# A change to a kernel

A Trainium2 kernel in raw Bass. Each change is traced through the code before it is run; then its result is given, and at the end why.

## The inputs

From the reference program:

~~~python
D_MODEL = 2048
BATCH = 1
SEQ = 256
DEPTH = 1
A_HEADS = 16
A_KV_HEADS = 4
A_HEAD_DIM = 64
A_GROUP = A_HEADS // A_KV_HEADS
WINDOW = 128
A_BLOCK = 128
A_Q_WIDTH = A_HEADS * A_HEAD_DIM
A_KV_WIDTH = A_KV_HEADS * A_HEAD_DIM
N_BUCKETS = 32
MAX_DISTANCE = 128
B_HEADS = 4
B_KEY_DIM = 128
B_VAL_DIM = 256
B_QK_WIDTH = B_HEADS * B_KEY_DIM
B_V_WIDTH = B_HEADS * B_VAL_DIM
B_GATE_RANK = 16
B_GATE_TAU = 16.0
B_CHUNK = 64
D_FF = -(-(8 * D_MODEL) // (3 * 256)) * 256
EPS = 1e-6
NEG_INF = -1e30
IN_SPLITS = (A_Q_WIDTH, A_KV_WIDTH, A_KV_WIDTH,
             B_QK_WIDTH, B_QK_WIDTH, B_V_WIDTH, B_GATE_RANK, B_V_WIDTH,
             D_MODEL, D_MODEL)
IN_WIDTH = sum(IN_SPLITS)
CHUNK = 64
Q_BLOCK = 128
CONV_WIDTH = 1024
CONV_K = 3
MLA_HEADS = 16
Q_LORA = 512
KV_LORA = 512
QK_NOPE = 128
QK_ROPE = 64
V_HEAD = 128
MLA_WIDTH = MLA_HEADS * V_HEAD
ROPE_THETA = 10000.0
MEM_TOKENS = 256
MEM_HEADS = 4
MEM_HEAD_DIM = 256
MEM_WIDTH = MEM_HEADS * MEM_HEAD_DIM
def setup_inputs(seed=0):
    out = dict(first_inputs(seed))
    for name, value in second_inputs(seed + 1).items():
        if name != "x":
            out[name + "_2"] = value
    return out
def setup_inputs(seed=0):
    import zlib
    import numpy as np
    out = dict(_drawn_inputs(seed))
    spreads = {}
    factors = {'norm_mix_g': 3.198,
     'sinks': 20.586,
     'b_gate': 3.283,
     'gla_norm_g': 7.158,
     'norm_ffn_g': 3.615,
     'norm_g_2': 4.453,
     'mla_q_norm_g_2': 39.067,
     'mla_kv_norm_g_2': 45.684,
     'mla_qn_nope_g_2': 40.134,
     'mla_qn_rope_g_2': 56.894,
     'mla_kn_nope_g_2': 42.416,
     'mla_kn_rope_g_2': 60.505,
     'mem_norm_g_2': 36.856,
     'mem_qn_g_2': 38.818,
     'mem_kn_g_2': 44.351}
    for name, (base, spread) in spreads.items():
        noise = np.random.default_rng([zlib.crc32(name.encode()), seed]).standard_normal(out[name].shape)
        drawn = base * np.exp(spread * noise) if base else spread * noise
        out[name] = __import__('jax').numpy.asarray(drawn.astype(out[name].dtype))
    for name, factor in factors.items():
        out[name] = (out[name] * factor).astype(out[name].dtype)
    return out
~~~

## The kernel

This version passes the check below. Parts that the changes do not touch are left out, as marked.

~~~python
from contextlib import ExitStack, contextmanager
import numpy as np
import concourse.bass as bass
from concourse import mybir
ALU = mybir.AluOpType
ACT = mybir.ActivationFunctionType
AX = mybir.AxisListType
F32 = mybir.dt.float32
F32R = mybir.dt.float32r
I32 = mybir.dt.int32
P = 128
S = 256
T = S // P
D = 2048
KT = D // P
CW = 512
NEG = -1e30
EPS = 1e-6
AH, AKV, AD = 16, 4, 64
AG = AH // AKV
BH, BK, BV = 4, 128, 256
# ... lines 22 to 46 left out
GAINS = (("norm_mix_g", 16), ("norm_ffn_g", 16), ("norm_g_2", 16), ("mem_norm_g_2", 16), ("mla_q_norm_g_2", 4),
# ... lines 48 to 55 left out
GRAN = 1024
RAW, SPL = 8, 4
BIASW = 384
BCOPY = 16
def shape_constants():
# ... lines 61 to 71 left out
    at, cols, o = {}, [], 0
    for name, a in parts.items():
        a = np.asarray(a, np.float32)
        at[name] = (o, a.shape[1])
# ... lines 76 to 89 left out
class Count:
    def __init__(self):
        self.n, self.i, self.stride = 0, None, 0
    def at(self, k=0):
        v = self.n + k
        return v if self.i is None else v + self.i * self.stride
    def next(self, by=1):
        self.n += by
        return self.at()
    def rounds(self, size, k=0):
        v = (self.n + k) // size
        return v if self.i is None else v + self.i * (self.stride // size)
    def slot(self, size, k=0):
        assert self.stride % size == 0
        return (self.n + k) % size
@contextmanager
def engine_loop(eng, n, counts):
    starts = {c: c.n for c in counts}
    with eng.Fori(0, n) as i:
        for c, by in counts.items():
            c.i, c.stride = i, by
        yield i
        for c, by in counts.items():
            assert c.n - starts[c] == by, (c.n - starts[c], by)
    for c, by in counts.items():
        c.i, c.stride, c.n = None, 0, starts[c] + n * by
# ... lines 116 to 118 left out
    eng.wait_ge(sem, value)
class Chunk:
    def __init__(self, name, x, x0, kts, per, w, weight, col, step=0):
        self.name, self.x, self.x0, self.kts, self.per, self.w = name, x, x0, kts, per, w
        self.stacked = name in STACKED
# ... lines 124 to 129 stand in the diff
    def pairs(name, x, x0, kts, weight, col, n=D // CW):
        return (name, n // 2, [Chunk(name, x, x0, kts, 2, CW, weight, col + k * CW, 2 * CW) for k in range(2)])
    out = []
    out += [one("qa", "A", 0, KT, "w_in", C1["qa"]), one("qa", "A", 0, KT, "w_in", C1["qa"] + CW)]
    out += [one("kva", "A", 0, KT, "w_in", C1["ka"])]
    out += [one("qb", "A", 0, KT, "w_in", C1["qb"]), one("kb", "A", 0, KT, "w_in", C1["kb"])]
    out += [one("vb", "A", 0, KT, "w_in", C1["vb"] + k * CW) for k in range(2)]
    out += [one("ob", "A", 0, KT, "w_in", C1["ob"] + k * CW) for k in range(2)]
    out += [one("glow", "A", 0, KT, "w_in", C1["glow"], w=RANK, per=16)]
    for ks in ((0, 1, 2), (3,)):
        out += [one("gate_a", "A", 0, KT, "w_in", C1["ga"] + k * CW) for k in ks]
        out += [one("proj_a", "B", 0, 8, "w_proj_a", k * CW) for k in ks]
# ... lines 142 to 180 left out
def build(nc, ap, out, scratch):
    SEG = segments()
    ALL = [(c, k) for _, n, cs in SEG for k in range(n) for c in cs]
    with ExitStack() as ctx:
        def sb(name, shape, dt=F32):
            return ctx.enter_context(nc.sbuf_tensor(name, shape, dt))
        def sem(name):
            return ctx.enter_context(nc.semaphore(name))
        raw = sb("raw", [P, RAW, GRAN])
        w_hi = sb("w_hi", [P, SPL, GRAN], F32R)
        w_lo = sb("w_lo", [P, SPL, GRAN], F32R)
        w_hi32 = w_hi[:].bitcast(F32)
        XH = {n: sb(f"x_hi_{n}", [P, KT, S], F32R) for n in "AB"}
        XL = {n: sb(f"x_lo_{n}", [P, KT, S], F32R) for n in "AB"}
        xres = sb("xres", [P, T, D])
        stage = sb("stage", [P, 4, CW])
        work = sb("work", [P, 2048])
        etmp = sb("etmp", [P, T, CW])
# ... lines 199 to 205 left out
        sm = sb("sm", [P, 128])
# ... lines 207 to 209 left out
        ident = con("ident")
# ... lines 211 to 231 left out
        gtmp = work[:, 0:1024].rearrange("p (t n) -> p t n", t=T)
        bias_row = work[0:AH, 0:BIASW]
        onehot = work[0:NB, 512:512 + BIASW]
        rel_b = work[0:NB, 1024:1024 + AH]
        bmask = work[0:AH, 1536:1536 + BIASW]
# ... lines 237 to 242 stand in the diff
        mem_scores, mem_probs = area(38, 2), area(40, 2)
        memv = area(44, 8).rearrange("p (t n) -> p t n", t=T)
        cgt = area(0, 4).rearrange("p (t n) -> p t n", t=T)
        bgt = area(4, 4).rearrange("p (t n) -> p t n", t=T)
        vT = arena[:, 8 * 256:8 * 256 + 4 * (S + 2)].rearrange("p (k s) -> p k s", k=4)
        cvT = work[:, 0:1024], area(40, 4)
# ... lines 249 to 253 left out
        rot = work[:, 12 * DN:12 * DN + 256].rearrange("p (k h n) -> p k h n", k=4, h=2)
# ... lines 255 to 268 left out
        ezs = area(32, 4).rearrange("p (t n) -> p t n", t=T)
        eq_squares = area(0, 4).rearrange("p (t n) -> p t n", t=T)
        eqT = area(36, 2).rearrange("p (k s) -> p k s", k=2)
        grow_first, grow = arena[0:GAINS[0][1], 0:P], arena[0:NG - GAINS[0][1], P:2 * P]
        x_squared = area(24, 16).rearrange("p (k t n) -> p k t n", k=4, t=T)
# ... lines 274 to 280 stand in the diff
            return x[:, k] if len(x.shape) == 4 else x[:, :, k * CW:(k + 1) * CW]
        acc = [ctx.enter_context(nc.psum_tensor(f"acc{i}", [P, T, 512], F32)) for i in range(2)]
        bankt = ctx.enter_context(nc.psum_tensor("banks", [P, 4, 512], F32))
        landed = [sem(f"landed{i}") for i in range(RAW)]
        hi_done, lo_done = sem("hi_done"), sem("lo_done")
        w_used = sem("w_used")
        acc_free = [sem("acc_free0"), sem("acc_free1")]
        unit_src, unit_done, unit_free = sem("unit_src"), sem("unit_done"), sem("unit_free")
        act_req, act_done = sem("act_req"), sem("act_done")
        step = sem("step")
# ... lines 291 to 308 left out
        def _(sp):
            def x_quarter(k):
                sp.dma_start(cols(xres, k), cols(ap["x"].rearrange("(t p) n -> p t n", p=P), k)).then_inc(x_in[k], 16)
            def constants():
# ... lines 313 to 320 left out
                sp.dma_start(sinks[:], ap["sinks"].rearrange("(a n) -> a n", a=1).to_broadcast([P, AH])).then_inc(small_in, 16)
                sp.dma_start(rope_g[:, 0, :], ap["mla_qn_rope_g_2"].rearrange("(a n) -> a n", a=1).to_broadcast([P, DR])).then_inc(small_in, 16)
                sp.dma_start(rope_g[:, 1, :], ap["mla_kn_rope_g_2"].rearrange("(a n) -> a n", a=1).to_broadcast([P, DR])).then_inc(small_in, 16)
# ... lines 324 to 326 left out
            G = Count()
            for name, n, chunks in SEG:
# ... lines 329 to 348 left out
                if name == "kva":
                    sp.wait_ge(b_ready, 16)
                    for q in range(0, P, BCOPY):
                        shifted = bass.AP(scratch.tensor, P - 1 - q, [[BIASW, BCOPY], [P * (BIASW + 1), AH], [1, 2 * P]])
                        sp.dma_start(bias_t[q:q + BCOPY], shifted).then_inc(b_ready, 16)
            for k in range(3):
                sp.wait_ge(out_ready, k + 1)
                sp.dma_start(out.rearrange("(t p) n -> p t n", p=P)[:, :, k * CW:(k + 1) * CW],
                             xres[:, :, k * CW:(k + 1) * CW]).then_inc(stored, 16)
            for t in range(T):
                sp.wait_ge(out_ready, 4 + t)
                sp.dma_start(out[t * P:(t + 1) * P, 3 * CW:], xres[:, t, 3 * CW:]).then_inc(stored, 16)
            sp.wait_ge(stored, 16 * 5)
        @block.tensor
# ... lines 363 to 369 stand in the diff
                hi = w_hi[:, s, 0:per * w].rearrange("p (k n) -> p k n", k=per)
                lo = w_lo[:, s, 0:per * w].rearrange("p (k n) -> p k n", k=per)
                for k in range(per):
                    kt = g * per + k
                    for t in range(T):
                        xh = XH[c.x][:, c.x0 + kt, t * P:(t + 1) * P]
                        xl = XL[c.x][:, c.x0 + kt, t * P:(t + 1) * P]
                        o = acc[bank][:, t, 0:w]
                        mm(o, xh, hi[:, k, :], start=(kt == first_k), stop=False)
                        mm(o, xh, lo[:, k, :], start=False, stop=False)
                        last = mm(o, xl, hi[:, k, :], start=False, stop=(kt == (last_k or c.kts) - 1))
                last.then_inc(w_used, 1)
                G.n += 1
            def stacked(c):
                w = c.w
                o = acc[C.slot(2)][:, 0, 0:S]
                for g in range(c.grans):
                    pe.wait_ge(lo_done, G.at(1))
# ... lines 388 to 392 left out
                    last.then_inc(w_used, 1)
# ... lines 394 to 413 left out
            def one(name):
                chunk(next(c for c in singles if c.name == name))
# ... lines 416 to 438 left out
            def unit(fill, taken=False):
                pe.wait_ge(unit_src, U.at(1))
                if taken:
                    pe.wait_ge(unit_free, U.at())
                need(pe, unit_free, U.at(-3))
                u = U.slot(4)
                last = fill(bankt[:, u, :], stage[:, u, :])
                last.then_inc(unit_done, 1)
                U.n += 1
            def tr(o, i):
                return pe.transpose(o, i, ident[0:i.shape[0], 0:i.shape[0]])
            def turn_pair(b, s):
# ... lines 451 to 458 left out
            def next_one(name):
                return next(c for c in singles if c.name == name)
# ... lines 461 to 568 left out
            for h in range(BH):
# ... lines 570 to 582 left out
                def read_out(bk, s, h=h):
                    for t in range(T):
                        mm(bk[:, t * BV:(t + 1) * BV], att[:, t, :], vb[:, t, h * BV:(h + 1) * BV], start=(t == 0), stop=False,
                           skip_group_check=True)
# ... lines 587 to 597 left out
                unit(turn_pair)
            for nm in ("gate_a", "proj_a"):
                one(nm)
            run("gate_b")
            activations()
            product_and_turn("proj_b", merged1, "w_out")
            n, chunks = next((n, cc) for nm, n, cc in SEG if nm == "ffn_up")
# ... lines 605 to 622 stand in the diff
                need(pe, acc_free[C.slot(2)], C.rounds(2))
                for g in range(c.grans):
                    if g == at:
                        unit(turn_pair)
                        unit(turn_pair)
                    granule(c, g, C.slot(2))
# ... lines 629 to 635 stand in the diff
            FS = Count()
            def down_step(o, k, s, quarters, first, last):
                for t in range(T):
                    xh, xl = XH["B"][:, k, t * P:(t + 1) * P], XL["B"][:, k, t * P:(t + 1) * P]
                    for q in quarters:
                        hi, lo = w_hi[:, s, q * CW:(q + 1) * CW], w_lo[:, s, q * CW:(q + 1) * CW]
                        mm(o[q][t], xh, hi, start=first, stop=False)
                        mm(o[q][t], xh, lo, start=False, stop=False)
                        ins = mm(o[q][t], xl, hi, start=False, stop=last)
                return ins
            def down_pass(o, part):
                for j in range(FG):
# ... lines 648 to 653 left out
                    for k in range(2 if part and end else 4):
                        pe.wait_ge(lo_done, G.at(1))
                        down_step(o, b + k, G.slot(SPL), (0, 1), j == 0 and k == 0, end and k == 3).then_inc(w_used, 1)
                        G.n += 1
                if part:
                    pe.wait_ge(lo_done, G.at(2))
                    down_step(o, b + 2, G.slot(SPL), (0,), False, False)
                    down_step(o, b + 3, G.slot(SPL, 1), (0,), False, True).then_inc(part_done, 1)
                    for k in (2, 3):
                        down_step(o, b + k, G.slot(SPL), (1,), False, k == 3).then_inc(w_used, 1)
# ... lines 664 to 765 left out
            def mla_pair(ks, uq, ukv, *others, turn=False):
# ... lines 767 to 785 left out
                for h, t, o in sorted(both, key=lambda b: b[0]):
                    mm(o, qnT[:, h, t * P:(t + 1) * P], knT[:, h, 0:(t + 1) * P], start=(t == 0), stop=False,
                       skip_group_check=True)
                for h, t, o in both:
                    rows = slice(h * DR, (h + 1) * DR)
                    last = mm(o, qrT[rows, t * P:(t + 1) * P], krT[rows, 0:(t + 1) * P], start=False, stop=(t == T - 1),
                              skip_group_check=True)
# ... lines 793 to 827 left out
            first = c.grans - 2
# ... lines 829 to 832 left out
            for t in range(T):
                for g in range(2):
                    hi, lo = (w[:, G.slot(SPL, g), :].rearrange("p (k n) -> p k n", k=c.per) for w in (w_hi, w_lo))
                    for k in range(c.per):
                        kt = (first + g) * c.per + k
                        xh, xl = XH[c.x][:, kt, t * P:(t + 1) * P], XL[c.x][:, kt, t * P:(t + 1) * P]
# ... lines 839 to 843 left out
        class Walk:
# ... lines 845 to 848 left out
            def split_next(self, most=SPL):
                if self.next:
                    self.ahead(self.head(self.next - 1, None) - self.part)
                if self.next < len(ALL):
                    self.next, self.part = self.next + 1, 0
                    self.ahead(self.head(self.next - 1, most))
                else:
                    self.next += 1
# ... lines 857 to 868 left out
            def more(self):
                self.ahead(min(2, self.head(self.next - 1, None) - self.part))
            def background(self, n, begun=True, lead=0):
                first = self.next - 1 if begun else self.next
# ... lines 873 to 902 left out
            def bank(self, k=0):
                return bankt[:, self.U.slot(4, k), :]
            def slot(self, k=0):
                return stage[:, self.U.slot(4, k), :]
        @block.scalar
        def _(act):
# ... lines 909 to 914 left out
            def split(c):
# ... lines 916 to 918 left out
                if c.stacked:
                    hi = w_hi[:, s, 0:2 * n].rearrange("p (k d n) -> p k d n", d=2, n=c.w)[:, :, 0, :]
# ... lines 921 to 948 left out
            def skip_units(n):
                W.U.n += n
# ... lines 951 to 960 left out
            def evac_tanh(c):
                act.wait_ge(act_req, W.R.at(1))
                half_tanh(etmp[:], c).then_inc(act_done, 1)
# ... lines 964 to 966 left out
            def done_chunk(c=None):
                W.C.n += 1
                W.E.n += (c or ALL[W.next - 2][0]).grans
# ... lines 970 to 973 left out
            def gated(*into):
                for dst in into or (None,):
                    W.split_next()
                    if dst is None:
                        evac_tanh(ALL[W.next - 2][0])
                    else:
                        evac_gate(dst, ALL[W.next - 2][0])
                    done_chunk()
                    W.more()
            def softmax(heads, width, x=work):
                for h in range(heads):
                    act.wait_ge(act_req, W.R.at(1))
                    w, o = width(h)
                    act.activation(x[:, o:o + w], x[:, o:o + w], ACT.Exp, bias=sm[:, 16 + h:17 + h],
                                          accum_out=sm[:, 24 + h:25 + h]).then_inc(act_done, 1)
# ... lines 989 to 1016 left out
            act.dma_start(copies, bias_row.unsqueeze(1).to_broadcast([AH, BCOPY, BIASW])).then_inc(b_ready, 16)
# ... lines 1018 to 1026 left out
            for g in range(AKV):
                for b in range(T):
# ... lines 1029 to 1032 left out
                    act.wait_ge(act_req, W.R.at(1))
                    act.activation(sm[:, 32:36], sm[:, 28:32], ACT.Exp).then_inc(act_done, 1)
# ... lines 1035 to 1037 left out
                    if (g, b) == (AKV - 1, T - 1):
                        for k in range(2):
                            act.dma_start(w_up[k * RANK:(k + 1) * RANK, :], ap["w_gate_up"]).then_inc(gla_in, 16)
                        act.dma_start(b_gate, ap["b_gate"].rearrange("(a n) -> a n", a=1).to_broadcast([P, BH * BK])).then_inc(gla_in, 16)
                        act.dma_start(gla_g, ap["gla_norm_g"].rearrange("(a n) -> a n", a=1).to_broadcast([P, BV])).then_inc(gla_in, 16)
# ... lines 1043 to 1046 left out
                    act.wait_ge(act_req, W.R.at(1))
                    act.activation(XH["B"][:, 2 * g:2 * g + 2, b * P:(b + 1) * P],
                                   W.bank()[:, 0:S].rearrange("p (k s) -> p k s", k=2), ACT.Copy).then_inc(act_done, 1)
# ... lines 1050 to 1052 left out
            for t in range(T):
                act.wait_ge(act_req, W.R.at(1 + t))
                act.activation(gtmp[:, t, :], gtmp[:, t, :], ACT.Exp, scale=-1.0).then_inc(astep, 1)
            for t in range(T):
                act.wait_ge(astep, A.next())
                act.activation(gtmp[:, t, :], gtmp[:, t, :], ACT.Ln, bias=1.0).then_inc(act_done, 1)
                W.R.next()
            skip_units(T)
            for t in range(T):
                W.back(2)
                act.wait_ge(unit_done, W.U.at(1))
                act.wait_ge(act_req, W.R.at(1))
                act.activation(gtmp[:, 0, :], W.bank(), ACT.Exp, scale=1.0 / TAU)
                act.activation(gtmp[:, 1, :], W.bank(), ACT.Exp, scale=-1.0 / TAU).then_inc(act_done, 1)
# ... lines 1067 to 1069 left out
                act.wait_ge(act_req, W.R.at(1))
                act.activation(gtmp[:, 0, :], W.bank(), ACT.Exp, scale=1.0 / TAU).then_inc(act_done, 1)
# ... lines 1072 to 1077 left out
            act.wait_ge(act_req, W.R.at(1))
            act.activation(dec[:, 0:16], W.bank()[:, 0:16], ACT.Exp, scale=1.0 / TAU).then_inc(act_done, 1)
            W.R.next()
            skip_units(1)
            for h in range(BH):
                W.back(3)
                W.back(3)
                skip_units(3)
                act.wait_ge(unit_done, W.U.at(1))
                act.activation(etmp[:, 0, :], W.bank(), ACT.Square).then_inc(squares_done, 1)
                skip_units(1)
                if h == BH - 1:
                    W.ahead(2)
                split_unit("B", 8 + 2 * h)
            W.back_end()
            gated(cols(merged1, 3))
            plain()
            gated(*(cols(side1, k) for k in range(4)))
# ... lines 1096 to 1123 stand in the diff
            skip_units(2)
            plain()
            def hidden_split(j):
                act.wait_ge(act_req, W.R.at(1))
                if j == FG + 4:
                    act.dma_start(fin_g, ap["norm_final_g"].rearrange("(a n) -> a n", a=1).to_broadcast([P, D])).then_inc(fin_in, 16)
                b, o = 4 * (j % 2), 4 * (j % FG)
                for k in range(4):
                    ins = act.activation(XH["B"][:, b + k, :], ffT[:, o + k, :], ACT.Copy)
                ins.then_inc(act_done, 1)
# ... lines 1134 to 1161 left out
            for h2 in range(2):
                gated()
                W.split_next(SPL - 1)
                act.wait_ge(w_used, W.E.at(this().grans))
                act.activation(eq_squares, acc[W.C.slot(2)][:], ACT.Square).then_inc(squares_done, 1)
# ... lines 1167 to 1169 left out
                for hh in range(2):
# ... lines 1171 to 1178 left out
                    act.wait_ge(act_req, W.R.at(1))
# ... lines 1180 to 1183 left out
                    ins.then_inc(act_done, 1)
# ... lines 1185 to 1192 left out
            def conv_split(h):
                for p in range(2):
                    act.wait_ge(act_req, W.R.at(1))
                    kt = 4 * h + 2 * p
                    act.activation(XH["B"][:, kt:kt + 2, :].rearrange("p k s -> p (k s)"), cvT[h][:, p * 512:(p + 1) * 512],
                                   ACT.Copy).then_inc(act_done, 1)
# ... lines 1199 to 1230 left out
            def evac_unit(dst, n, scale=1.0):
                act.wait_ge(unit_done, W.U.at(1))
                act.activation(dst, W.bank()[:, 0:n], ACT.Copy, scale=scale).then_inc(unit_free, 1)
                W.U.n += 1
            def mla_pair(i, pr):
                uq, ukv = mla_cc[(0, 3, 7, 10)[pr]:][:2]
                W.background(1 + pr % 2, False, 2)
                act.wait_ge(w_used, W.E.next(uq.grans))
# ... lines 1239 to 1247 left out
                act.wait_ge(w_used, W.E.next(ukv.grans))
# ... lines 1249 to 1286 left out
        def _(dve):
# ... lines 1288 to 1290 left out
            SRC, REQ, SQ = Count(), Count(), Count()
# ... lines 1292 to 1308 left out
            TT, TS, STT, CP = dve.tensor_tensor, dve.tensor_scalar, dve.scalar_tensor_tensor, dve.tensor_copy
# ... lines 1310 to 1362 left out
            def ask_high():
                dve.sem_inc(act_req, 1)
                REQ.n += 1
            def low_part(dst, kt, gain=None, asked=False):
# ... lines 1367 to 1371 left out
                hi, lo = XH[dst], XL[dst]
# ... lines 1373 to 1436 left out
            def take_silu(dst, c=None):
                if c is None:
                    W.split_next()
                    c = this()
                a = ask_tanh(c)
                W.more()
                STT(dst, etmp[:], 1.0, a[:], ALU.add, ALU.mult).then_inc(acc_free[W.C.slot(2, -1)], 1)
                dve.wait_ge(acc_free[W.C.slot(2, -1)], W.C.rounds(2, 1))
# ... lines 1445 to 1469 left out
            def take(c):
# ... lines 1471 to 1473 left out
                into = places.pop(0)
# ... lines 1475 to 1503 left out
            first = GAINS[0][1]
# ... lines 1505 to 1592 left out
            for g in range(AKV):
                for b in range(T):
# ... lines 1595 to 1637 left out
                    more = 1 if (g, b) == (AKV - 1, T - 1) else 3
                    dve.sem_inc(unit_src, more)
# ... lines 1640 to 1650 left out
                    dve.wait_ge(act_done, W.R.next())
                    half = [x["B"][:, 2 * g:2 * g + 2, b * P:(b + 1) * P] for x in (XL, XH)]
                    TT(half[0], W.bank()[:, 0:S].rearrange("p (k s) -> p k s", k=2), half[1].bitcast(F32), ALU.subtract).then_inc(unit_free, 1)
# ... lines 1654 to 1659 left out
            for t in range(T):
                dve.wait_ge(unit_done, W.U.at(1))
                z = etmp[:, t, :]
                STT(z, W.bank(), r_one[:, t:t + 1], b_gate, ALU.mult, ALU.add).then_inc(unit_free, 1)
                dve.wait_ge(unit_free, W.U.next())
                TS(loga[:, t, :], z, 0.0, None, ALU.min).then_inc(step, 1)
                dve.wait_ge(step, V.next())
                STT(gtmp[:, t, :], loga[:, t, :], -2.0, z, ALU.mult, ALU.add).then_inc(step, 1)
                dve.wait_ge(step, V.next())
                dve.sem_inc(act_req, 1)
                REQ.n += 1
            for t in range(T):
                dve.wait_ge(act_done, W.R.next())
# ... lines 1673 to 1677 left out
            for t in range(T):
# ... lines 1679 to 1683 left out
                dve.sem_inc(act_req, 1)
                REQ.n += 1
                dve.wait_ge(act_done, W.R.next())
                STT(qb[:, t, :], qb[:, t, :], float(BK) ** -0.5, gtmp[:, 0, :], ALU.mult, ALU.mult).then_inc(unit_free, 1)
# ... lines 1688 to 1692 left out
                dve.sem_inc(act_req, 1)
                REQ.n += 1
                dve.wait_ge(act_done, W.R.next())
# ... lines 1696 to 1702 left out
                for dst in (qdT, kdT):
                    dve.wait_ge(unit_done, W.U.at(1))
                    CP(dst[:, :, t * P:(t + 1) * P], W.bank().rearrange("p (h s) -> p h s", h=BH)).then_inc(unit_free, 1)
# ... lines 1706 to 1710 left out
            dve.sem_inc(act_req, 1)
            REQ.n += 1
            dve.wait_ge(act_done, W.R.next())
# ... lines 1714 to 1720 left out
            for h in range(BH):
# ... lines 1722 to 1732 left out
                CP(state[:, 0, :], even[:, 0:BV]).then_inc(step, 1)
                dve.wait_ge(step, V.next())
                dve.wait_ge(unit_done, W.U.at(2))
                STT(state[:, 1, :], state[:, 0, :], dec[:, h * 4 + 1:h * 4 + 2], odd[:, 0:BV], ALU.mult, ALU.add).then_inc(step, 1)
                dve.wait_ge(step, V.next())
                STT(state[:, 2, :], state[:, 1, :], dec[:, h * 4 + 2:h * 4 + 3], even[:, BV:2 * BV], ALU.mult, ALU.add).then_inc(unit_free, 2)
# ... lines 1739 to 1743 left out
                dve.tensor_reduce(sm[:, 0:2], etmp[:, 0, :].rearrange("p (t n) -> p t n", t=T), AX.X, ALU.add).then_inc(step, 1)
# ... lines 1745 to 1753 left out
                more = 1 if h == BH - 1 else 4
                dve.sem_inc(unit_src, more)
# ... lines 1756 to 1763 left out
            take_times(cols(merged1, 3))
            for k in range(4):
                take_sigmoid()
            product_and_turn("A", merged1, side1)
            for k in range(4):
                take_add(cols(xres, k))
                turned_quarter("B", k, GCOL["norm_ffn_g"], meanwhile=lambda: row_part(xres, k))
# ... lines 1771 to 1816 stand in the diff
            c3 = TWO_PI - c1 - c2
            posf, ang, turns, tmp = sm[:, 0:2], turns_at[:, 0], turns_at[:, 1], turns_at[:, 2]
            CP(posf, posi[:]).then_inc(step, 1)
            dve.wait_ge(step, V.next())
            for t in range(T):
                TS(ang[:, t * 32:(t + 1) * 32], con("inv_freq"), posf[:, t:t + 1], None, ALU.mult).then_inc(step, 1)
                dve.wait_ge(step, V.next())
            csv = cs[:]
            for k, (shift, add) in enumerate(((0.0, 0.0), (0.25, TWO_PI / 4))):
                TS(turns, ang, 1.0 / TWO_PI, shift, ALU.mult, ALU.add).then_inc(step, 1)
                dve.wait_ge(step, V.next())
                TS(turns, turns, 12582912.0, -12582912.0, ALU.add, ALU.add).then_inc(step, 1)
                dve.wait_ge(step, V.next())
                STT(tmp, turns, -c1, ang, ALU.mult, ALU.add).then_inc(step, 1)
                dve.wait_ge(step, V.next())
                STT(tmp, turns, -c2, tmp, ALU.mult, ALU.add).then_inc(step, 1)
                dve.wait_ge(step, V.next())
                STT(tmp, turns, -c3, tmp, ALU.mult, ALU.add).then_inc(step, 1)
                dve.wait_ge(step, V.next())
                TS(tmp, tmp, add, 3.1415925, ALU.add, ALU.min).then_inc(step, 1)
                dve.wait_ge(step, V.next())
                ins = TS(csv[:, :, k, :], tmp.rearrange("p (t n) -> p t n", t=T), -3.1415925, None, ALU.max)
                if k == 0:
                    ins.then_inc(step, 1)
                    dve.wait_ge(step, V.next())
                    W.some(1)
            ins.then_inc(act_req, 1)
            dve.wait_ge(act_req, REQ.next())
            W.R.next()
# ... lines 1846 to 1852 stand in the diff
            ffn_pass(n - 2)
            W.some(1)
            row_end()
            CP(r_mem, sm[:, 2:4]).then_inc(step, 1)
            dve.wait_ge(step, V.next())
            TS(r_mem_half, r_mem, 0.5, None, ALU.mult).then_inc(step, 1)
# ... lines 1859 to 1865 stand in the diff
                        v = x[:, t, h * w:h * w + dim]
                        ins = ttr(etmp[:, t, h * dim:(h + 1) * dim], v, v, sm[:, t * n + h:t * n + h + 1])
                ins.then_inc(step, 1)
                dve.wait_ge(step, V.next())
            def turn_keys(j):
                for hh in range(2):
                    dve.wait_ge(unit_done, W.U.at(1))
                    b = W.bank()
                    for k in range(2):
                        g = GCOL["mem_kn_g_2"] + k
                        ins = TS(memkT[:, (2 * j + hh + 2) % EH, k, :], b[:, k * S:(k + 1) * S], gcol[:, g:g + 1], None, ALU.mult)
# ... lines 1877 to 1879 left out
            def stage_keys():
                head_norms(kx, 2, ED, ED)
                rsqrt(4, ED)
                for hh in range(2):
                    s = stage[:, W.U.slot(4, hh), :].rearrange("p (t n) -> p t n", t=T)
                    TS(s[:, 0, :], kx[:, 0, hh * ED:(hh + 1) * ED], sm[:, 4 + hh:5 + hh], None, ALU.mult)
                    TS(s[:, 1, :], kx[:, 1, hh * ED:(hh + 1) * ED], sm[:, 6 + hh:7 + hh], None, ALU.mult).then_inc(unit_src, 1)
# ... lines 1887 to 1893 left out
            def hidden_split(j, meanwhile=None):
                if j >= 2:
                    dve.wait_ge(w_used, W.G.at(-4))
# ... lines 1897 to 1899 left out
                dve.wait_ge(act_done, W.R.next())
# ... lines 1901 to 1906 left out
            def square_parts(k):
                g = fin_g[:, k * CW:(k + 1) * CW]
                for t in range(T):
                    v = xres[:, t, k * CW:(k + 1) * CW]
                    ttr(etmp[:, 0, :], v, v, sm[:, 4 + 4 * t + k:5 + 4 * t + k])
                    TT(etmp[:, 1, :], v, g, ALU.mult).then_inc(step, 1)
                    dve.wait_ge(step, V.next())
                    ttr(etmp[:, 0, :], etmp[:, 1, :], etmp[:, 1, :], sm[:, 12 + 4 * t + k:13 + 4 * t + k]).then_inc(step, 1)
                    dve.wait_ge(step, V.next())
            hidden_split(0)
            take_scaled(cols(memv, 1), r_mem_half)
            for j in range(1, FG):
                hidden_split(j)
                W.ahead(4)
            hidden_split(FG)
            W.split_next()
# ... lines 1923 to 1929 stand in the diff
                dve.sem_inc(unit_src, 1)
                SRC.n += 1
            for j in range(FG + 1, 2 * FG):
                if j == FG + 7:
                    dve.wait_ge(fin_in, 16)
# ... lines 1935 to 1938 left out
                        low_part("A", kt, GCOL["norm_final_g"] + kt)
                    activations()
                if j == FG + 9:
                    TT(fin_sq, fin_g[:, 2 * CW:], fin_g[:, 2 * CW:], ALU.mult).then_inc(step, 1)
                    dve.wait_ge(step, V.next())
# ... lines 1944 to 1950 stand in the diff
                    SRC.n += 1
                    ask_high()
            dve.wait_ge(part_done, 1)
            add_part(2)
            W.split_next()
            dve.wait_ge(w_used, W.E.next(FT))
# ... lines 1957 to 1975 left out
            TS(sm[:, 20:22], sm[:, 0:2], 1.0 / D, EPS, ALU.mult, ALU.add).then_inc(step, 1)
# ... lines 1977 to 1984 left out
            CP(r_final, sm[:, 4:6]).then_inc(step, 1)
# ... lines 1986 to 1988 left out
            TS(r_two_half, r_two, 0.5, None, ALU.mult).then_inc(step, 1)
# ... lines 1990 to 1992 left out
            TS(r_two_square_half, r_two_square, 0.5, None, ALU.mult).then_inc(step, 1)
            dve.wait_ge(step, V.next())
            for h2 in range(2):
# ... lines 1996 to 2008 left out
                TT(four[0], four[0], r_two_square.unsqueeze(2).to_broadcast([P, T, 2]), ALU.mult).then_inc(step, 1)
                dve.wait_ge(step, V.next())
                rsqrt(4, ED)
                TT(four[1], four[1], r_two.unsqueeze(2).to_broadcast([P, T, 2]), ALU.mult).then_inc(step, 1)
                dve.wait_ge(step, V.next())
                for hh in range(2):
# ... lines 2015 to 2019 left out
                    else:
                        ins.then_inc(acc_free[W.C.slot(2, -1)], 1)
                        dve.wait_ge(acc_free[W.C.slot(2, -1)], W.C.rounds(2, 1))
                W.background(2)
                W.back(3)
                for hh in range(2):
# ... lines 2026 to 2034 left out
                    dve.tensor_reduce(sm[:, 16:18], W.bank().rearrange("p (t k) -> p t k", t=T), AX.X, ALU.max, negate=True).then_inc(step, 1)
                    dve.wait_ge(step, V.next())
                    TS(sm[:, 16:18], sm[:, 16:18], float(ED) ** -0.5, None, ALU.mult).then_inc(act_req, 1)
                    dve.wait_ge(act_req, REQ.next())
                    dve.wait_ge(act_done, W.R.next())
# ... lines 2040 to 2048 left out
                    CP(mem_probs, W.bank()).then_inc(unit_free, 1)
# ... lines 2050 to 2075 left out
            def conv_split(h):
                for p in range(2):
                    y = cvT[h][:, p * 512:(p + 1) * 512]
                    dve.wait_ge(unit_done, W.U.at(1))
                    TT(y, W.bank(), y, ALU.mult).then_inc(act_req, 1)
                    dve.wait_ge(act_req, REQ.next())
                    dve.wait_ge(act_done, W.R.next())
# ... lines 2083 to 2315 left out
    given.update(const=CONST, onehot=ONEHOT, bias_mask=BIAS_MASK)
# ... lines 2317 to 2324 left out
~~~

## The check

Each version is built for the chip and then run in the instruction-level simulator with its race detector on. The run must end, and the outputs must be finite and agree with the reference within bounds. A version can fail by a data race, a semaphore race, a deadlock, NaN or inf, wrong values, a read of memory that it has not written, or a refusal by the build. The simulator fills memory that was never written with NaN and refuses most reads of bytes that still belong to an earlier tile.

## Change 1, to the kernel above

~~~diff
--- before.py
+++ after.py
@@ -124,6 +124,7 @@
         self.weight, self.col, self.step = weight, col, step
         self.grans = kts // per
 STACKED = ("glow", "kr")
+TURNED = ("ffn_gate", "ffn_up")
 def segments():
     def one(name, x, x0, kts, weight, col, w=CW, per=2):
         return (name, 1, [Chunk(name, x, x0, kts, per, w, weight, col)])
@@ -237,6 +238,8 @@
         merged1 = area(22, 16).rearrange("p (k t n) -> p k t n", k=4, t=T)
         side1 = area(0, 16).rearrange("p (k t n) -> p k t n", k=4, t=T)
         ffT = area(0, 44).rearrange("p (k s) -> p k s", s=S)
+        hid = work[:, 0:1024].rearrange("p (t n) -> p t n", t=T)
+        r_rows, ones, r_diag = work[:, 1024:1024 + S], work[:, 1280:1280 + P], work[:, 1408:1408 + S].rearrange("p (t n) -> p t n", t=T)
         fin_g = area(8, 8)
         memx = area(28, 16).rearrange("p (t n) -> p t n", t=T)
         memkT = work[:].rearrange("p (h k s) -> p h k s", h=EH, k=2)
@@ -274,7 +277,7 @@
         turns_at = area(52, 0.75).rearrange("p (k n) -> p k n", k=3)
         r_one, r_one_half = sm[:, 64:66], sm[:, 66:68]
         r_final, r_two_half = sm[:, 108:110], sm[:, 112:114]
-        r_half, r_square = sm[:, 114:116], sm[:, 116:118]
+        r_half, r_one_ffn = sm[:, 114:116], sm[:, 116:118]
         r_mem, r_mem_half = sm[:, 118:120], sm[:, 120:122]
         r_two, r_two_square, r_two_square_half = sm[:, 122:124], sm[:, 124:126], sm[:, 126:128]
         def cols(x, k):
@@ -363,7 +366,26 @@
         def _(pe):
             G, C, U, XS = Count(), Count(), Count(), Count()
             mm = pe.matmul
+            def turned_granule(c, g, bank):
+                pe.wait_ge(lo_done, G.at(1))
+                s = G.slot(SPL)
+                hi = w_hi[:, s, :].rearrange("p (k n) -> p k n", k=c.per)
+                lo = w_lo[:, s, :].rearrange("p (k n) -> p k n", k=c.per)
+                for k in range(c.per):
+                    kt = g * c.per + k
+                    xh, xl = XH[c.x][:, kt, :], XL[c.x][:, kt, :]
+                    for n in range(CW // P):
+                        o = acc[bank][:, n // 2, (n % 2) * S:(n % 2 + 1) * S]
+                        cols_n = slice(n * P, (n + 1) * P)
+                        mm(o, hi[:, k, cols_n], xh, start=(kt == 0 and n % 2 == 0), stop=False, skip_group_check=True)
+                        mm(o, hi[:, k, cols_n], xl, start=False, stop=False, skip_group_check=True)
+                        last = mm(o, lo[:, k, cols_n], xh, start=False, stop=(kt == c.kts - 1), skip_group_check=True)
+                last.then_inc(w_used, 1)
+                G.n += 1
             def granule(c, g, bank, first_k=0, last_k=None):
+                if c.name in TURNED:
+                    turned_granule(c, g, bank)
+                    return
                 pe.wait_ge(lo_done, G.at(1))
                 s = G.slot(SPL)
                 per, w = c.per, c.w
@@ -605,18 +627,21 @@
             for k in range(3):
                 with_turn(next_one("w_out"), cols(xres, k))
             with_turn(chunks[0], cols(xres, 3), (0, 2, 4, 6))
+            def factors(bk, s):
+                for t in range(T):
+                    last = mm(bk[:, t * P:(t + 1) * P], ones, r_diag[:, t, :], start=True, stop=True)
+                return last
+            unit(factors)
             chunk(chunks[1])
             def ffn_pair(mem=None):
                 chunk(chunks[0])
-                for _ in range(2):
-                    unit(turn_pair)
                 if mem is None:
                     chunk(chunks[1])
                 else:
                     with_turn(chunks[1], cols(memx, mem))
             for k in range(4):
                 ffn_pair(k)
-            with engine_loop(pe, (n - 5) // 2, {G: 32, C: 4, U: 4}):
+            with engine_loop(pe, (n - 5) // 2, {G: 32, C: 4}):
                 ffn_pair()
                 ffn_pair()
             def with_pairs(c, at):
@@ -629,7 +654,7 @@
                 C.n += 1
             for _ in range(4):
                 activations()
-            with_pairs(next_one("mem_k"), 2)
+            one("mem_k")
             with_pairs(next_one("mem_k"), 4)
             with_pairs(next_one("mem_v"), 4)
             one("mem_v")
@@ -1096,28 +1121,32 @@
             product_and_turn("A")
             act.dma_start(memx, ap["mem_2"].rearrange("(t p) n -> p t n", p=P)).then_inc(mem_in, 16)
             product_and_turn("B", GCOL["norm_ffn_g"])
-            def ffn_pass(units=2, mem=None):
-                gated()
-                skip_units(units)
+            def ffn_pass(mem=None):
+                W.split_next()
+                act.wait_ge(act_req, W.R.at(1))
+                act.activation(etmp[:], hid[:], ACT.Tanh).then_inc(act_done, 1)
+                W.R.n += 1
+                done_chunk()
+                W.more()
                 plain()
                 if mem is not None:
                     for kt in (4 * mem, 4 * mem + 2):
                         split_unit("A", kt, GCOL["mem_norm_g_2"] + kt)
             n = FF // CW
-            ffn_pass(0)
+            skip_units(1)
+            ffn_pass()
             W.some(1)
             act.wait_ge(act_req, W.R.at(1))
             act.activation(cs[:].rearrange("p t c n -> p (t c n)"), cs[:].rearrange("p t c n -> p (t c n)"), ACT.Sin).then_inc(act_done, 1)
             W.R.next()
             for k in range(4):
                 ffn_pass(mem=k)
-            with engine_loop(act, (n - 7) // 2, {W.G: 32, W.E: 32, W.C: 4, W.R: 2, W.U: 4}):
+            with engine_loop(act, (n - 7) // 2, {W.G: 32, W.E: 32, W.C: 4, W.R: 2}):
                 ffn_pass()
                 ffn_pass()
             W.next += 2 * (n - 9)
             ffn_pass()
             ffn_pass()
-            skip_units(2)
             plain()
             skip_units(2)
             plain()
@@ -1771,46 +1800,52 @@
             row_end()
             TS(r_half, sm[:, 2:4], 0.5, None, ALU.mult).then_inc(step, 1)
             dve.wait_ge(step, V.next())
-            TT(r_square, sm[:, 2:4], r_half, ALU.mult).then_inc(step, 1)
-            dve.wait_ge(step, V.next())
-            hid = work[:, 0:1024].rearrange("p (t n) -> p t n", t=T)
+            CP(r_one_ffn, sm[:, 2:4])
+            dve.memset(ones, 1.0)
+            for t in range(T):
+                ins = TS(r_diag[:, t, :], ident, r_half[:, t:t + 1], None, ALU.mult)
+            ins.then_inc(unit_src, 1)
+            dve.wait_ge(unit_src, SRC.next())
+            four_by = r_rows.unsqueeze(1).to_broadcast([P, 4, S])
+            hid4 = hid.rearrange("p t (k s) -> p (t k) s", s=S)
             gate_c, up_c = next(cc for nm, _, cc in SEG if nm == "ffn_up")
-            def take_hidden(i):
-                for p in range(2):
-                    dve.wait_ge(unit_done, W.U.at(1))
-                    CP(ffT[:, bass.ds(i * 4 + 2 * p, 2), :], W.bank().rearrange("p (k s) -> p k s", k=2)).then_inc(unit_free, 1)
-                    dve.wait_ge(unit_free, W.U.next())
-            def ffn_pass(i, first=False, mem=None):
+            def ffn_pass(i, mem=None):
                 if mem is not None:
                     for p in range(2):
                         dve.sem_inc(unit_src, 1)
                         SRC.n += 1
                 W.split_next()
-                take_silu(hid, gate_c)
+                dve.wait_ge(w_used, W.E.next(gate_c.grans))
+                a = acc[W.C.slot(2)]
+                W.C.next()
+                if i is None:
+                    dve.wait_ge(unit_done, W.U.at(1))
+                    CP(r_rows, W.bank()[:, 0:S]).then_inc(unit_free, 1)
+                    dve.wait_ge(unit_free, W.U.next())
+                TT(hid4, a[:].rearrange("p t (k s) -> p (t k) s", s=S), four_by, ALU.mult).then_inc(acc_free[W.C.slot(2, -1)], 1)
+                dve.wait_ge(acc_free[W.C.slot(2, -1)], W.C.rounds(2, 1))
+                ask_high()
                 if mem is not None:
                     for p in range(2):
                         ask_high()
-                if not first:
-                    take_hidden(i - 1)
+                W.more()
+                dve.wait_ge(act_done, W.R.next())
+                STT(hid, etmp[:], 1.0, hid, ALU.add, ALU.mult).then_inc(step, 1)
+                dve.wait_ge(step, V.next())
                 W.split_next()
                 dve.wait_ge(w_used, W.E.next(up_c.grans))
                 a = acc[W.C.slot(2)]
                 W.C.next()
-                for t in range(T):
-                    ins = STT(hid[:, t, :], a[:, t, :], r_square[:, t:t + 1], hid[:, t, :], ALU.mult, ALU.mult)
-                ins.then_inc(acc_free[W.C.slot(2, -1)], 1)
+                into = ffT[:, 0:4, :] if i is None else ffT[:, bass.ds(i * 4, 4), :]
+                TT(into, a[:].rearrange("p t (k s) -> p (t k) s", s=S), hid4, ALU.mult).then_inc(acc_free[W.C.slot(2, -1)], 1)
                 dve.wait_ge(acc_free[W.C.slot(2, -1)], W.C.rounds(2, 1))
                 if mem is not None:
                     for kt in (4 * mem, 4 * mem + 2):
                         low_part("A", kt, GCOL["mem_norm_g_2"] + kt, asked=True)
                     activations()
-                for p in range(2):
-                    CP(stage[:, W.U.slot(4, p), :].rearrange("p (t n) -> p t n", t=T), hid[:, :, p * 256:(p + 1) * 256]).then_inc(unit_src, 1)
-                    dve.wait_ge(unit_src, SRC.next())
-                if mem is not None:
                     row_part(memx, mem)
             n = FF // CW
-            ffn_pass(0, True)
+            ffn_pass(None)
             TWO_PI = 6.283185307179586
             c1 = 6.28125
             c2 = 2029 / 2 ** 20
@@ -1846,7 +1881,7 @@
             dve.wait_ge(mem_in, 16)
             for k in range(4):
                 ffn_pass(k + 1, mem=k)
-            with engine_loop(dve, (n - 7) // 2, {W.G: 32, W.E: 32, W.C: 4, W.U: 4, W.R: 2, SRC: 4, REQ: 2}) as i:
+            with engine_loop(dve, (n - 7) // 2, {W.G: 32, W.E: 32, W.C: 4, W.R: 2, REQ: 2, V: 2}) as i:
                 ffn_pass(i * 2 + 5)
                 ffn_pass(i * 2 + 6)
             W.next += 2 * (n - 9)
@@ -1859,7 +1894,6 @@
             dve.wait_ge(step, V.next())
             ffn_pass(n - 1)
             W.more()
-            take_hidden(n - 1)
             def head_norms(x, n, dim, w):
                 for t in range(T):
                     for h in range(n):
@@ -1923,7 +1957,7 @@
             dve.wait_ge(w_used, W.E.next(FT))
             for t in range(T):
                 x = xres[:, t, 0:2 * CW].rearrange("p (q n) -> p q n", q=2)
-                ins = TT(x, bankt[:, 2 * t:2 * t + 2, :], x, ALU.add)
+                ins = STT(x, bankt[:, 2 * t:2 * t + 2, :], r_one_ffn[:, t:t + 1], x, ALU.mult, ALU.add)
             ins.then_inc(step, 1)
             dve.wait_ge(step, V.next())
             for p in range(4):
@@ -1944,7 +1978,10 @@
             def add_part(k):
                 a = acc[W.C.slot(2)]
                 W.C.next()
-                TT(cols(xres, k), a[:], cols(xres, k), ALU.add).then_inc(acc_free[W.C.slot(2, -1)], 1)
+                for t in range(T):
+                    v = xres[:, t, k * CW:(k + 1) * CW]
+                    ins = STT(v, a[:, t, :], r_one_ffn[:, t:t + 1], v, ALU.mult, ALU.add)
+                ins.then_inc(acc_free[W.C.slot(2, -1)], 1)
                 dve.wait_ge(acc_free[W.C.slot(2, -1)], W.C.rounds(2, 1))
                 for p in range(2):
                     dve.sem_inc(unit_src, 1)
~~~

### Trace

1. Hunks in order.
 - `TURNED`: new tuple of chunk names.
 - Views: `hid` moves to build scope (work 0:1024). `r_rows` is work 1024:1280, `ones` 1280:1408, `r_diag` 1408:1664.
 - sm 116:118 is renamed `r_one_ffn`.
 - PE: `turned_granule` writes `acc[bank]` with weights stationary; `granule` dispatches to it.
 - PE: `unit(factors)` is added, the two `turn_pair` units per pass are removed, and U leaves the loop.
 - PE: the first `mem_k` uses `one`.
 - ACT: tanh reads `hid`; unit skips are changed and U leaves the loop.
 - DVE: factor setup, a new `ffn_pass`, loop counts lose U and SRC and gain V:2, and `take_hidden` is gone.
 - DVE: the down sums become STT with `r_one_ffn`.

2. PSUM layout. `acc[i]` is [P, 2, 512] fp32, two 2 KiB banks. For n=0..3 the output is bank n//2, columns (n%2)*256 onward, 256 wide, so each matmul stays in one bank. Does the pair sharing a bank lose sums? At kt=0, n=0 issues start=True, then two adds. n=1 issues start=False on columns whose bits the n=0 start cleared, so its first matmul overwrites. No start follows in that bank until the next chunk: n=2 starts the other bank, and kt=1..15 all add. The Trainium skill's PSUM page describes exactly this idiom for disjoint columns. The sums are right.

3. Operands. `w_hi[:, s, :]` is 1024 wide, giving k=2, n=512 for per=2. `hi[:, k, cols_n]` is 128 columns and `xh` is [128, 256]. Both are F32R, and the three products hi·xh, hi·xl, lo·xh match the old set. Omitting `c.x0` matters only if it is nonzero; contraction over 16 tiles of B leaves only x0=0. The ffn `Chunk` names lie in lines left out. `first_k`/`last_k` are ignored: the stop flag carries no arithmetic, and whether `with_turn` passes a `first_k` is also left out.

4. Arithmetic. The old result was (1+tanh)·gate·up·r·r/2. The new one sets hid = gate·r/2, then (1+tanh(hid))·hid = silu(r·gate), then multiplies by raw up. One factor r is missing per token. The down product is linear in each token, so r can be applied at its output. Quarters 0 and 1 get it in `STT(x, bankt..., r_one_ffn...)`; quarters 2 and 3 go through `add_part`, now also STT. Every printed down addition is scaled.

5. Factor unit. `r_diag[:, t, :]` is ident times `r_half[:, t]`. With `ones` stationary, out[p, s] = r_half[s, t], stored at t*128+s, which is the token order of the acc columns. The second start=True in that bank clears bits, not the t=0 data. DVE copies 0:256, all written. Both operands are F32 and reside in SBUF.

6. Is `r_diag` or `ones` read too soon? The last TS carries `then_inc(unit_src, 1)`, and the memset and the t=0 TS precede it in the strict FIFO of VectorE. The PE waits `unit_src` at U+1. DVE then waits `unit_src` itself before going on, which also covers the `CP(r_one_ffn, ...)` in front.

7. Can the factor unit deadlock? DVE increments `unit_src` before its gate `w_used` wait. PE finishes gate chunk 0, then finds the increment coming from DVE code that needs only the turned quarter inside chunk 0. DVE waits `w_used`, then `unit_done`, both before PE needs anything further. The order closes without a cycle.

8. Unit counts. First pass: PE 1, DVE `SRC.next()` and `W.U.next()`, ACT `skip_units(1)`. Memory passes: PE two in `with_turn`, DVE SRC.n += 1 twice, ACT two `split_unit`. Later passes have none. At the end PE loses one pair, ACT loses one `skip_units(2)`, DVE loses `take_hidden(n-1)`. All three agree. The net unit shift is -22+1 = -21, odd, so later slots rotate; printed users take the slot from U. Left-out code that assumes a slot parity cannot be judged.

9. Loop counts. FF=5632, n=11. DVE passes: None, 1..4, loop i=0,1 gives 5,6 and 7,8, then 9 and 10. PE: first pair, four memory pairs, three trips of two: 11. Per trip G=4*8=32, C=4. DVE per trip: one `ask_high` per pass gives REQ 2, one `W.R.next()` each gives R 2, one `V.next()` each gives V 2, no SRC or U. ACT `W.R.n += 1` twice gives 2. Every assertion value matches. The ACT pass uses `done_chunk` and `W.more`, as `gated` did.

10. Request order. In a memory pass DVE posts three `act_req` increments: tanh, then two highs. ACT takes tanh first at R+1, then `plain()`, then two `split_unit`. DVE waits `act_done` at R+1, which tanh meets; `low_part(asked=True)` comes later. All requests come from DVE in queue order. `W.more()` before the `act_done` wait needs only ACT splits that follow tanh, and tanh needs only the request already posted.

11. `hid` and `etmp` hazards. TT writes `hid`, completion is awaited through `acc_free`, then `act_req`. ACT reads `hid`, writes `etmp`, raises `act_done`. The STT follows that wait and ends in a `step` wait. The up TT reads `hid` and is awaited on `acc_free`; the next pass overwrites afterwards. For chunk c the value awaited is (c+2)//2, correct for its slot. The gate and up TTs each take one PSUM input and one SBUF input; the zero-step broadcast is the SBUF input.

12. ffT is now written one pass earlier. Block i covers areas 4i..4i+3. Pass 0 writes 0..3, old `side1`, already consumed by `product_and_turn`. `memx` is 28..43 and is first hit by pass 7, while its units end in pass 4. DVE's pass-4 `row_part(memx, 3)` precedes pass 7 on the same queue, with several awaited instructions between. `fin_g` is 8..15, loaded only at `j == FG + 4`, after the first reads of ffT; that request is unchanged.

13. Removed waits. `take_hidden(n-1)` formerly showed that PE had left XH["B"]. The last pass waits `w_used` for all eight up granules, attached to the last matmul of each, before `hidden_split(0)`. PE's reads of B are over. `memkT` covers `r_rows` and `hid`; its writes come after the last pass's awaited TT. PE's reads of `ones` and `r_diag` ended before the `unit_done` wait of pass 0.

14. Lifetime of sm 116:118 now reaches `add_part(3)`. Printed writers between use 0:28, 108:113 and 118:122, none in 116:118. Whether `row_part` scratch reaches work 1024:1280 is in lines left out; printed neighbours such as `square_parts` use `etmp`.

15. Weighing: no printed line gives a fault. The riskiest new access is the shared-bank accumulation, closed by `start=(kt == 0 and n % 2 == 0)`; next is `r_rows` read through all passes, whose write is closed by `dve.wait_ge(unit_free, W.U.next())`. The remaining risk sits in left-out uses of slot parity and scratch. The version is expected to pass.

Verdict before the run: it passes the check (chance of passing: 84 in 100).

### Result

The version passed the check. It also gave the right result on a Trainium2 chip.

## Why change 1 passed

A near version failed with a data race:

~~~text
RaceCondition: Single-core race (core 0)
READ(sm) without proper synchronization with prior op WRITE(sm) which is DVE instruction #788, but this READ is only synchronized with DVE instructions through #786.
Prior Instruction I-20105 : DVE TensorReduce out=[dt.float32@sm_set:[[128, 128], [1, 2]]] in=[dt.float32@sm_set+4:[[128, 128], [4, 2], [1, 4]]] op=AluOpType.add axis=AxisListType.X  update:S[step]++1
[cut]
~~~

From that version to this one:

~~~diff
--- before.py
+++ after.py
@@ -1882,5 +1882,5 @@
             for k in range(4):
                 ffn_pass(k + 1, mem=k)
-            with engine_loop(dve, (n - 7) // 2, {W.G: 32, W.E: 32, W.C: 4, W.R: 2, REQ: 2}) as i:
+            with engine_loop(dve, (n - 7) // 2, {W.G: 32, W.E: 32, W.C: 4, W.R: 2, REQ: 2, V: 2}) as i:
                 ffn_pass(i * 2 + 5)
                 ffn_pass(i * 2 + 6)
~~~

The easiest place to break was the count of `step` in the DVE loop. Each new `ffn_pass` ends its silu product with `then_inc(step, 1)` and `dve.wait_ge(step, V.next())`. One trip holds two passes, and `(n - 7) // 2` is 2 trips with n = 11, so the machine adds 4 to `step`.

The Python body is traced once and moves `V` by 2. The entry `V: 2` makes `engine_loop` set `c.stride`, so each wait rises with `i`, and afterwards `c.n = starts[c] + n * by` gives +4.

In the near version `V` is not in the dictionary. `at()` then returns a fixed number, the second trip's waits are already met by the first trip's increments, and every later `step` wait is 2 too low. The message fits this: the `sm` read is synchronized only through DVE #786, while the `TensorReduce` that wrote it, with `S[step]++1`, is #788; these are DVE instruction numbers, not `step` counts. The message prints the writer but cuts the reader; a later DVE read of `sm` is likely.

The deciding rule comes from the code of `Count` and `engine_loop`: the assert checks only counters that are listed. The Trainium skill's Vector page adds that program order alone does not make a same-engine read after write safe. The kernel before this change had no printed `step` wait in its loop passes, so it needed no `V` entry.

The trace in hindsight. The forecast was right. Step 9 decided it: "one `V.next()` each gives V 2" matches two passes per trip, and it is the count that the near version lacks.

Step 14 is false in "108:113": the printed writes of `sm[:, 108:110]` and `sm[:, 112:114]` come after `add_part(3)`. So does the printed write of `r_two_square_half` at 126:128, which follows the one to 112:114. Nothing there reaches 116:118.

Steps 3, 8 and 14 rested partly on left-out lines: `c.x0`, a `first_k` argument, slot parity and `row_part` scratch. The pass, in the simulator and on the chip, shows no harm from them. Step 15 ranked the shared bank and `r_rows` as riskiest and did not name the `step` count.

To carry over. When a change adds an increment and wait pair inside a hardware loop whose body is traced once, check that its counter is listed in the loop's dictionary with the per-trip total, because the loop's assert sees only listed counters and a missing one leaves every later wait too low.
